# A change to a kernel

A Trainium2 kernel in raw Bass. Each change is traced through the code before it is run; then its result is given, and at the end why.

## The inputs

From the reference program:

~~~python
D_MODEL = 1024
BATCH = 1
SEQ = 512
DEPTH = 2
CTX_LEN = 256
GRID_W = 64
N_POOL_GROUPS = 4
POOL_GROUP = 128
POOL_WIDTH = N_POOL_GROUPS * POOL_GROUP
POOL_WINDOWS = (2, 4, 8, 16)
GLA_HEADS = 4
GLA_DK = 64
GLA_DV = 128
GLA_KW = GLA_HEADS * GLA_DK
GLA_VW = GLA_HEADS * GLA_DV
GATE_RANK = 16
GATE_TAU = 16.0
CHUNK = 64
D_FF = 2816
N_MOD = 9
EPS = 1e-6
OFF_K = 0
OFF_V = OFF_K + GLA_KW
OFF_AF = OFF_V + GLA_VW
OFF_AB = OFF_AF + GATE_RANK
OFF_Q = OFF_AB + GATE_RANK
OFF_R = OFF_Q + GLA_KW
OFF_POOL = OFF_R + GLA_VW
OFF_GP = OFF_POOL + POOL_WIDTH
OFF_GG = OFF_GP + D_MODEL
IN_COLS = OFF_GG + D_MODEL
kernel_name = "hybrid_pool_gla_macaron_dit"
_drawn_inputs = setup_inputs
def setup_inputs(seed: int = 0) -> dict:
    key = jax.random.key(seed)
    ks = jax.random.split(key, 24)
    f32 = jnp.float32
    L = DEPTH
    def nrm(k, shape, fan):
        return jax.random.normal(k, shape, f32) * (fan ** -0.5)
    def near_one(k, shape):
        return 1.0 + 0.02 * jax.random.normal(k, shape, f32)
    def small(k, shape, s):
        return s * jax.random.normal(k, shape, f32)
    return {
        "x": jax.random.normal(ks[0], (BATCH, SEQ, D_MODEL), f32),
        "c": jax.random.normal(ks[1], (BATCH, D_MODEL), f32),
        "ctx": jax.random.normal(ks[2], (BATCH, CTX_LEN, D_MODEL), f32),
        "c_ctx": jax.random.normal(ks[3], (D_MODEL,), f32),
        "w_mod": nrm(ks[4], (L, D_MODEL, N_MOD * D_MODEL), D_MODEL),
        "b_mod": small(ks[5], (L, N_MOD * D_MODEL), 0.02),
        "norm_w": near_one(ks[6], (L, 3, D_MODEL)),
        "ffn1_up": nrm(ks[7], (L, D_MODEL, 2 * D_FF), D_MODEL),
        "ffn1_down": nrm(ks[8], (L, D_FF, D_MODEL), D_FF),
        "w_in": nrm(ks[9], (L, D_MODEL, IN_COLS), D_MODEL),
        "w_af_up": nrm(ks[10], (L, GATE_RANK, GLA_KW), GATE_RANK),
        "b_af": small(ks[11], (L, GLA_KW), 0.1),
        "w_ab_up": nrm(ks[12], (L, GATE_RANK, GLA_KW), GATE_RANK),
        "b_ab": small(ks[13], (L, GLA_KW), 0.1),
        "gla_norm_w": near_one(ks[14], (L, GLA_DV)),
        "pool_w": nrm(ks[15], (L, N_POOL_GROUPS, POOL_GROUP, POOL_GROUP), POOL_GROUP),
        "pool_scale": near_one(ks[16], (L, POOL_WIDTH)),
        "w_br_pool": nrm(ks[17], (L, POOL_WIDTH, D_MODEL), POOL_WIDTH),
        "w_br_gla": nrm(ks[18], (L, GLA_VW, D_MODEL), GLA_VW),
        "w_out": nrm(ks[19], (L, D_MODEL, D_MODEL), D_MODEL),
        "ffn2_up": nrm(ks[20], (L, D_MODEL, 2 * D_FF), D_MODEL),
        "ffn2_down": nrm(ks[21], (L, D_FF, D_MODEL), D_FF),
        "final_norm_w": near_one(ks[22], (D_MODEL,)),
    }
def setup_inputs(seed=0):
    import zlib
    import numpy as np
    out = dict(_drawn_inputs(seed))
    spreads = {}
    factors = {'b_af': 3.124, 'b_ab': 3.597, 'gla_norm_w': 8.0, 'pool_scale': 6.014, 'final_norm_w': 2.82}
    for name, (base, spread) in spreads.items():
        noise = np.random.default_rng([zlib.crc32(name.encode()), seed]).standard_normal(out[name].shape)
        drawn = base * np.exp(spread * noise) if base else spread * noise
        out[name] = __import__('jax').numpy.asarray(drawn.astype(out[name].dtype))
    for name, factor in factors.items():
        out[name] = (out[name] * factor).astype(out[name].dtype)
    return out
~~~

## The kernel

This version passes the check below. Parts that the changes do not touch are left out, as marked.

~~~python
from contextlib import ExitStack
import numpy as np
import concourse.bass as bass
from concourse import mybir
P = 128
D = 1024
SEQ = 512
CTX = 256
NT = SEQ + CTX
DEPTH = 2
GRID_W = 64
GRID_H = SEQ // GRID_W
# ... lines 13 to 33 left out
DC = D // P
# ... lines 35 to 38 left out
MODJ = MODC // 2
START_JOBS = 2 * DC // 2
THIRDS = ((0, 8), (8, 8), (16, 6))
SQ_ADDED = DC - 2
# ... lines 43 to 59 left out
BOTH = ((0, SEQ), (SEQ, CTX))
LATENT = ((0, SEQ),)
# ... lines 62 to 85 stand in the diff
        for ffn in range(2):
            first = layer == 0 and ffn == 0
# ... lines 88 to 94 stand in the diff
                if s == len(slots) - 1:
# ... lines 96 to 103 left out
    two = lambda what, off, i: [(what, off + (2 * i + s) * P, P, 2 * i + s) for s in range(2)]
# ... lines 105 to 112 left out
def parts_of(kind, layer, what=None):
    if layer == DEPTH - 1 and (kind in ("gates", "out") or what in ("q", "r", "u")):
        return LATENT
    return BOTH
def phase_parts(ph):
    return ph["parts"]
def build(nc, t):
    plan = make_plan()
    ctx = ExitStack()
    def sem(name):
        return ctx.enter_context(nc.semaphore(name))
# ... lines 124 to 126 left out
    wraw = sb("wraw", [P, 4, DC, P])
    whi = sb("whi", [P, 2, DC, P], F32R)
    wlo = sb("wlo", [P, 2, DC, P], F32R)
# ... lines 130 to 134 left out
    gate = sb("gate", [P, 2 * DC])
# ... lines 136 to 138 left out
    rstd = sb("rstd", [P, NT])
    tok = sb("tok", [P, HEADS * NBLK])
    class Layout:
        def __init__(self):
            self.stack, self.n = ExitStack(), 0
        def __call__(self, name, shape, dt=F32):
            return self.stack.enter_context(nc.sbuf_tensor(name, shape, dt))
        def skip(self, kib, name):
            return self(name, [P, kib * 256])
        def done(self):
            self.stack.close()
    lay = Layout()
    hhi = lay("hhi", [P, DC * NT], F32R)
    hlo = lay("hlo", [P, DC * NT], F32R)
    mhi = lay("mhi", [P, DC * NT], F32R)
    mlo = lay("mlo", [P, DC * NT], F32R)
# ... lines 155 to 159 left out
    lay = Layout()
# ... lines 161 to 166 left out
    lay = Layout()
    lay.skip(96, "pad_ffn")
    ssq = lay("ssq", [P, NT])
    sq = lay("sq", [P, 2, NT])
# ... lines 171 to 173 left out
    modraw = lay("modraw", [P, 2, DC, 2 * P])
# ... lines 175 to 180 stand in the diff
    rsil = lay("rsil", [P, 4, NT])
# ... lines 182 to 194 left out
    lay = Layout()
# ... lines 196 to 205 left out
    lay = Layout()
# ... lines 207 to 209 left out
    lay = Layout()
# ... lines 211 to 213 left out
    lay = Layout()
# ... lines 215 to 217 left out
    ps = ctx.enter_context(nc.psum_tensor("ps", [P, 8 * 512], F32))
    def bank(b, c0=0, n=512):
        return ps[:, 512 * b + c0:512 * b + c0 + n]
    def pair_ps(b, s, part, rows=P):
        t0, n = part
        c = 512 * (3 * b + s) if t0 == 0 else 512 * (3 * b + 2) + CTX * s
        return ps[0:rows, c:c + n]
    w_loaded = [sem(f"w_loaded{i}") for i in range(4)]
    hi_split = sem("hi_split")
    lo_split = sem("lo_split")
    w_used = sem("w_used")
    pair_free = sem("pair_free")
# ... lines 230 to 236 left out
    set_up = sem("set_up")
# ... lines 238 to 247 left out
    mod_sum = sem("mod_sum")
# ... lines 249 to 254 stand in the diff
    bc_ready = sem("bc_ready")
    ht_ready = sem("ht_ready")
# ... lines 257 to 295 left out
    def repeat(eng, start, end, first, body):
# ... lines 297 to 301 left out
        elif end > start:
# ... lines 303 to 310 stand in the diff
    def at_least(eng, s, value):
        if not isinstance(value, int) or value > 0:
            eng.wait_ge(s, value)
# ... lines 314 to 319 left out
    class Steps:
        def __init__(self, eng, s):
            self.eng, self.s, self.n = eng, s, 0
        def link(self, ins):
            self.n += 1
            ins.then_inc(self.s, 1)
# ... lines 326 to 344 stand in the diff
    def m_base_merge(l):
        return m_base(l, 1) - DC
    def h_base(a):
        return 2 * DC * a - DC * max(0, a - (4 * DEPTH - 2)) + DC * max(0, a - (4 * DEPTH - 1))
    def follows_norm(ph):
        return ph["kind"] in ("proj", "gates") or (ph["kind"] == "up" and ph["third"] == 0)
    def second_unit(ph):
        unit = ph["unit"] + 1
        return unit, unit % 4, unit % 2
# ... lines 354 to 358 left out
        unit, misc = u0, MISC * l
        for n, units in enumerate(proj_pairs()):
# ... lines 361 to 367 left out
                outs = [(pt, pair_ps(pair % 2, s, pt)) for pt in parts_of("proj", l, what)]
# ... lines 369 to 475 left out
    def w_load_count(unit, slot4):
        return 4 * unit + (16 - 4 * slot4)
    def proj_scalar(act, steps, l, u0, p0, split_hi):
        unit, misc = u0, MISC * l
        for n, units in enumerate(proj_pairs()):
# ... lines 481 to 575 left out
        unit, misc = u0, MISC * l
        for n, units in enumerate(proj_pairs()):
# ... lines 578 to 702 left out
        buf = gates_phase(l)["pair"] % 2
# ... lines 704 to 718 left out
    with ctx:
        block = ctx.enter_context(nc.Block())
# ... lines 721 to 727 stand in the diff
                    sp.wait_ge(mod_step, DC * 2 * (job - START_JOBS - 1))
                sp.dma_start(modraw[:, buf], wm[layer][:, :, ds((job - layer * MODJ) * 2 * P, 2 * P)]
                             ).then_inc(mod_loaded[buf], 16)
            def load_unit(unit, slot, src, k, cols=P):
                at_least(sp, lo_split, unit - 3)
                sp.dma_start(wraw[:, slot, 0:k, 0:cols], src).then_inc(w_loaded[slot], 16)
# ... lines 734 to 745 left out
            for ph in plan:
# ... lines 747 to 771 left out
                for a, b, jobs in segments(ph):
                    def body(i, jobs=jobs):
                        nxt = sp.snap((i + 1) * P) if kind == "gates" else 0
                        for h in range(2):
                            for s in range(2):
# ... lines 777 to 784 left out
                                elif h == 0:
                                    src, k = w_in[:, :, ds(OFF_GP + s * D - P + nxt, P)], DC
                                else:
# ... lines 788 to 795 stand in the diff
            sp.wait_ge(stored, 16 * XBLK)
# ... lines 797 to 811 stand in the diff
                pe.wait_ge(lo_split, unit + 2)
                for n_pt, pt in enumerate(parts):
# ... lines 814 to 817 left out
                    for k, s in order:
# ... lines 819 to 821 left out
                        for w, a in ((whi, hhi), (whi, hlo), (wlo, hhi)):
                            o = pair_ps(buf, s, LATENT[0])[:, t0:t0 + n] if halves else pair_ps(buf, s, pt)
                            opens, closes = (t0 == 0, t0 > 0) if halves else (t0 == 0 or s == 0, t0 == 0 or s == 1)
                            mm = nc.tensor.matmul(
# ... lines 826 to 828 left out
                                skip_group_check=True)
# ... lines 830 to 849 stand in the diff
                for pt in parts:
# ... lines 851 to 858 stand in the diff
                    for h in range(2):
# ... lines 860 to 880 left out
            pe.wait_ge(cond_ready, 1)
# ... lines 882 to 888 stand in the diff
                    mm.then_inc(bc_ready, 1)
# ... lines 890 to 898 left out
            transpose_first_mod(START_JOBS // 2 - 1)
# ... lines 900 to 914 stand in the diff
                parts = phase_parts(ph)
# ... lines 916 to 921 left out
                for a, b, jobs in segments(ph):
                    def body(i, jobs=jobs):
                        for h in range(2):
                            pair, buf = p0 + 2 * i + h, (p0 + h) % 2
                            at_least(pe, pair_free, pair - 1)
                            if is_split_ahead(ph, i, h, 1):
# ... lines 928 to 932 left out
                                first_pair(u0, buf, norm_parts(ph), h_base(4 * l + (2 if kind == "gates" else 3 * ph["ffn"])),
                                           between, second_half(n_ph))
# ... lines 935 to 946 stand in the diff
                                if kind == "up":
                                    mm = unit_products(unit, slot, DC, hhi, hlo, outs, None)
                                elif kind == "down":
                                    wait = (m_ready, m_before + 1) if first else None
# ... lines 951 to 960 left out
                                mm.then_inc(w_used, 1)
                            if jobs:
                                mod_sums(j0 + 2 * i + h, (j0 + h) % 2)
# ... lines 964 to 971 stand in the diff
                at_least(pe, out_row, j - 1)
# ... lines 973 to 975 left out
# ... lines 976 to 985 stand in the diff
                nc.scalar.activation(sq[:, (j if isinstance(j, int) else 0) % 2, 0:c], x[:, ds(j * NT, c)],
                                     ACT.Square).then_inc(sq_ready, 1)
            def root(n, parts):
                act.wait_ge(var_ready, n + 1)
                b, nb = parts[0][0] // P, sum(pt[1] for pt in parts) // P
                nc.scalar.activation(tok[:, b:b + nb], bank(7, 256 + b, nb), ACT.Sqrt, bias=eps[:, 0:1],
                                     scale=1.0 / D).then_inc(std_ready, 1)
            def hi_chunk(i, a, l, which, parts, tmp):
# ... lines 994 to 996 left out
                sh = cond_of(parts[c]) * DEPTH * MODC + l * MODC + 3 * which * DC + j
# ... lines 998 to 1004 stand in the diff
# ... lines 1005 to 1023 left out
            for n_ph, ph in enumerate(plan):
# ... lines 1025 to 1033 left out
                for a, b, jobs in segments(ph):
                    def body(i, jobs=jobs):
                        for h in range(2):
                            pair, buf = p0 + 2 * i + h, (p0 + h) % 2
                            unit = u0 + 4 * i + 2 * h
                            for s in range(1, 3):
# ... lines 1040 to 1051 stand in the diff
                                    ins = nc.scalar.activation(stmp[:, h, pt[0]:pt[0] + pt[1]], pair_ps(buf, 0, pt), ACT.Silu)
                                ins.then_inc(silu_done, 1)
                                act.wait_ge(pair_free, pair + 1)
# ... lines 1055 to 1066 left out
                            elif kind == "gates":
                                act.wait_ge(merge_ready, DC * l + i + 1)
                                col = act.snap((i + 1) * NT)
                                nc.scalar.activation(mhi[:, ds(col - NT, c)], mf[:, 1, ds(col - NT, c)],
                                                     ACT.Copy).then_inc(mhi_done, 1)
# ... lines 1072 to 1091 stand in the diff
                act.wait_ge(out_t, j + 1)
                nc.scalar.activation(orow[:, :, j * P:(j + 1) * P], bank(j % 2).rearrange("p (b n) -> p b n", b=XBLK),
                                     ACT.Copy).then_inc(out_row, 1)
        @block.vector
        def _(dve):
            steps = Steps(dve, dve_step)
            def split_lo(unit, slot4, slot2):
                dve.wait_ge(hi_split, unit + 1)
                nc.vector.tensor_tensor(wlo[:, slot2], wraw[:, slot4], whi[:, slot2].bitcast(F32),
                                        ALU.subtract).then_inc(lo_split, 1)
            def mod_accumulate(job, buf, ks):
# ... lines 1103 to 1105 left out
                for k in ks:
                    for c in range(2):
# ... lines 1108 to 1110 left out
                        else:
                            dve.wait_ge(mod_step, 2 * DC * (job - START_JOBS) + 2 * k - 1 + c)
                            ins = nc.vector.scalar_tensor_tensor(
# ... lines 1114 to 1124 left out
            def reciprocals(n, parts):
                dve.wait_ge(std_ready, n + 1)
                b, nb = parts[0][0] // P, sum(pt[1] for pt in parts) // P
                nc.vector.reciprocal(tok[:, b:b + nb], tok[:, b:b + nb]).then_inc(rec_ready, 1)
# ... lines 1129 to 1145 left out
            def amplitudes(l, which):
                dve.wait_ge(mod_done, mod_needed(l, 3 * which + 2))
                for e in range(2):
                    sc = e * DEPTH * MODC + l * MODC + (3 * which + 1) * DC
                    steps.link(nc.vector.scalar_tensor_tensor(
                        out=amul[:, e * DC:(e + 1) * DC], in0=modv[:, sc:sc + DC], scalar=1.0,
                        in1=vecs[:, l, ROW_NORM + which * DC:ROW_NORM + (which + 1) * DC],
                        op0=ALU.add, op1=ALU.mult))
# ... lines 1154 to 1172 left out
            def norm_step(i, a, l, which, parts, tmp, factor):
                if i < DC * len(parts):
                    scaled(i, a, parts, tmp, factor)
                if i:
                    rest(i - 1, a, l, which, parts, tmp)
# ... lines 1178 to 1186 stand in the diff
            for l in range(DEPTH):
# ... lines 1188 to 1198 left out
            for n_ph, ph in enumerate(plan):
# ... lines 1200 to 1202 left out
                if kind == "proj":
                    proj_vector(dve, steps, l, u0, p0, split_lo)
                    gla_vector(dve, steps, l, u0, lambda i: norm_step(
                        i, 4 * l + 2, l, 1, parts_of("gates", l),
# ... lines 1207 to 1213 stand in the diff
                        g0 = e * DEPTH * MODC + l * MODC + w * DC
# ... lines 1215 to 1218 left out
                for a, b, jobs in segments(ph):
                    def body(i, jobs=jobs):
                        for h in range(2):
                            pair, buf = p0 + 2 * i + h, (p0 + h) % 2
# ... lines 1223 to 1231 stand in the diff
                                split_lo(unit + 2, (u0 + 2 * h + 2) % 4, u0 % 2)
                            if jobs:
                                mod_accumulate(job, (j0 + h) % 2, range(DC // 2, DC))
                            if kind == "up":
                                dve.wait_ge(silu_done, s0 + 2 * i + h + 1)
                                at_least(dve, m_ready, m0 + 2 * i + h - 1)
                                for pt in parts:
                                    ins = nc.vector.tensor_tensor(mtmp[:, h, pt[0]:pt[0] + pt[1]], pair_ps(buf, 1, pt),
# ... lines 1240 to 1245 left out
                            elif kind in ("down", "out"):
                                dve.wait_ge(w_used, unit + 2)
                                for s in range(2):
                                    n = 4 * i + 2 * h + s
                                    for t0, m in parts:
                                        e = cond_of((t0, m))
                                        ins = nc.vector.scalar_tensor_tensor(
                                            out=x[:, ds(n * NT + t0, m)], in0=pair_ps(buf, s, (t0, m)),
# ... lines 1254 to 1266 stand in the diff
                                dve.wait_ge(w_used, unit + 2)
                                dve.wait_ge(pair_free, pair)
                                for s in range(2):
                                    for t0, m in parts:
                                        v = mf[:, s, ds(i * NT + t0, m)]
                                        ins = nc.vector.tensor_tensor(v, pair_ps(buf, s, (t0, m)), v, ALU.mult)
# ... lines 1273 to 1277 left out
                                nc.vector.tensor_tensor(mlo[:, ds(i * NT, c)], mf[:, 1, ds(i * NT, c)],
                                                        mhi[:, ds(i * NT, c)].bitcast(F32),
                                                        ALU.subtract).then_inc(m_ready, 1)
# ... lines 1281 to 1299 stand in the diff
                at_least(dve, out_t, j - 1)
                nc.vector.scalar_tensor_tensor(out=htmp[:, j % 2, 0:SEQ], in0=x[:, j * NT:j * NT + SEQ],
                                               scalar=vecs[:, 1, ROW_X1 + j:ROW_X1 + j + 1], in1=ps[:, 3072:3072 + SEQ],
                                               op0=ALU.mult, op1=ALU.mult).then_inc(ht_ready, 1)
# ... lines 1304 to 1314 stand in the diff
                    "p (r c) -> p r c", c=n + w)[:, :, a:b]
# ... lines 1316 to 1326 left out
            def pool_groups(l, p0):
                pool.wait_ge(s_mix, 16 * 5 * (l + 1))
                for g, w in enumerate(WINDOWS):
# ... lines 1330 to 1357 left out
                    ins = nc.gpsimd.tensor_tensor(tokens, free, tokens, ALU.subtract)
                    if l < DEPTH - 1:
# ... lines 1360 to 1368 left out
                            steps.link(nc.gpsimd.tensor_tensor(free[:, :, a:b], sums[:, :, a:b], rec, ALU.mult))
# ... lines 1370 to 1382 stand in the diff
                    pool_groups(l, p0)
# ... lines 1384 to 1393 left out
                    for h in range(HEADS):
                        pool.wait_ge(o_used, o_before(l, h // 2) + blocks(l))
                        nc.gpsimd.tensor_tensor(rsil[:, h, 0:c], bsum[:, h, 0:c], rsil[:, h, 0:c],
# ... lines 1397 to 1407 stand in the diff
def constants():
# ... lines 1409 to 1436 left out
~~~

## The check

Each version is built for the chip and then run in the instruction-level simulator with its race detector on. The run must end, and the outputs must be finite and agree with the reference within bounds. A version can fail by a data race, a semaphore race, a deadlock, NaN or inf, wrong values, a read of memory that it has not written, or a refusal by the build. The simulator fills memory that was never written with NaN and refuses most reads of bytes that still belong to an earlier tile.

## Change 1, to the kernel above

~~~diff
--- before.py
+++ after.py
@@ -62,24 +62,19 @@
 LATENT_HALVES = ((0, SEQ // 2), (SEQ // 2, SEQ // 2))
 def make_plan():
     plan, unit, pair, job = [], 0, 0, START_JOBS
-    def add(kind, layer, pairs, ffn=0, third=0, jobs=0, units=None, parts=BOTH, half=None):
+    def add(kind, layer, pairs, ffn=0, third=0, jobs=0, units=None, parts=BOTH, ahead=None):
         nonlocal unit, pair, job
         units = 2 * pairs if units is None else units
-        plan.append(dict(kind=kind, layer=layer, ffn=ffn, third=third, unit=unit, pair=pair, parts=parts, half=half,
+        plan.append(dict(kind=kind, layer=layer, ffn=ffn, third=third, unit=unit, pair=pair, parts=parts, ahead=ahead,
                          pairs=pairs, units=units, job=job if plan else job - 2, jobs=jobs))
         unit, pair, job = unit + units, pair + pairs, job + jobs
-    def add_halves(kind, layer, ffn, halves, **more):
-        for half, part in enumerate(halves):
-            add(kind, layer, DC // 2, ffn, parts=(part,), half=half, **more)
     def add_ffn(layer, ffn, jobs):
         end = layer == DEPTH - 1 and ffn == 1
         parts = LATENT if end else BOTH
         for t, (_, n) in enumerate(THIRDS):
             add("up", layer, n, ffn, t, jobs[2 * t], parts=parts)
-            if t < len(THIRDS) - 1 or end:
-                add("down", layer, DC // 2, ffn, t, jobs[2 * t + 1], parts=parts)
-            else:
-                add_halves("down", layer, ffn, BOTH, third=t)
+            add("down", layer, DC // 2, ffn, t, jobs[2 * t + 1], parts=parts,
+                ahead=BOTH if t == len(THIRDS) - 1 and not end else None)
     left = DEPTH * MODJ - START_JOBS
     slots = [n for _, k in THIRDS for n in (k, DC // 2)]
     for layer in range(DEPTH):
@@ -88,7 +83,8 @@
             if ffn == 1:
                 add("proj", layer, 9, units=17)
                 add("gates", layer, 2 * DC, parts=parts_of("gates", layer))
-                add_halves("out", layer, 0, parts_of("out", layer) if layer < DEPTH - 1 else LATENT_HALVES)
+                add("out", layer, DC // 2, parts=parts_of("out", layer),
+                    ahead=BOTH if layer < DEPTH - 1 else LATENT_HALVES)
             jobs = []
             for s, n in enumerate(slots):
                 room = n if not first else n - 2 if s == 0 else n
@@ -175,6 +171,11 @@
     macc = lay("macc", [P, 2, 2, 2 * P])
     lay.done()
     lay = Layout()
+    lay.skip(123, "pad_more")
+    whi_more = lay("whi_more", [P, 2, DC, P], F32R)
+    wlo_more = lay("wlo_more", [P, 2, DC, P], F32R)
+    lay.done()
+    lay = Layout()
     lay.skip(48, "pad_proj")
     kq = lay("kq", [P, 4, NT])
     vt = lay("vt", [P, NBLK, VW])
@@ -249,6 +250,8 @@
     mod_done = sem("mod_done")
     sq_ready = sem("sq_ready")
     sq_used = sem("sq_used")
+    ahead_done = sem("ahead_done")
+    ahead_x = sem("ahead_x")
     var_ready = sem("var_ready")
     std_ready = sem("std_ready")
     rec_ready = sem("rec_ready")
@@ -303,8 +306,10 @@
             with eng.Fori(start, end) as i:
                 body(i)
     def segments(ph):
-        if ph is plan[-1] or ph["half"] == 1:
+        if ph is plan[-1]:
             return [(a, a + 1, False) for a in range(ph["pairs"] // 2)]
+        if ph["ahead"]:
+            return [(0, 1, False)]
         j0 = 1 if ph is plan[0] else 0
         j = j0 + ph["jobs"] // 2
         return [(a, b, w) for a, b, w in ((0, j0, False), (j0, j, True), (j, ph["pairs"] // 2, False)) if a < b]
@@ -326,19 +331,29 @@
             self.eng.wait_ge(self.s, self.n)
     def last_norm_out(ph):
         return (ph["kind"] == "down" and ph["third"] == 2) or ph["kind"] == "out"
-    for n_, ph_ in enumerate([p for p in plan if last_norm_out(p)]):
-        ph_["norm"] = n_ + 1
+    norm, sq_count, used_count, split = 1, DC, SQ_ADDED, 0
+    for ph_ in plan:
+        if last_norm_out(ph_):
+            ph_.update(norm=norm, sq=sq_count, used=used_count, split=split)
+            two = ph_["ahead"] is not None
+            norm, split = norm + 1 + two, split + two
+            sq_count, used_count = sq_count + (DC + DC // 2 if two else DC), used_count + (DC if two else SQ_ADDED)
     LAST_NORM = plan[-1]["norm"]
     def cond_of(part):
         return int(part[0] >= SEQ)
     def part_blocks(part):
         return range(part[0] // P, (part[0] + part[1]) // P)
-    def followed(ph):
-        n_ph = plan.index(ph)
-        nxt = plan[n_ph + 2 - ph["half"]]
+    def following(ph):
+        nxt = plan[plan.index(ph) + 1]
         return nxt, {"proj": 1}.get(nxt["kind"], 2 * nxt["ffn"])
     def norm_parts(nxt):
-        return LATENT_HALVES if nxt["layer"] == DEPTH - 1 and nxt["ffn"] == 1 and nxt["kind"] == "up" else phase_parts(nxt)
+        before = plan[plan.index(nxt) - 1] if nxt is not plan[0] else nxt
+        return before["ahead"] or phase_parts(nxt)
+    def tail_slots(ph, s):
+        unit = ph["unit"] + DC // 2 + s
+        return (whi, wlo, unit % 2) if s < 2 else (whi_more, wlo_more, s - 2)
+    def jobs_before(ph):
+        return min(ph["job"] + ph["jobs"], DEPTH * MODJ)
     def m_base(l, ffn, third=0):
         hidden = sum(n for _, n in THIRDS)
         return hidden * (2 * l + ffn) + DC * (l + ffn) + sum(n for _, n in THIRDS[:third])
@@ -721,7 +736,8 @@
         @block.sync
         def _(sp):
             wm = [t["w_mod"][l].rearrange("(c p) n -> p c n", p=P) for l in range(DEPTH)]
-            def load_mod(job, layer, buf):
+            def load_mod(job, layer, buf, unit):
+                at_least(sp, w_used, unit)
                 if isinstance(job, int) and job < START_JOBS + 2:
                     sp.wait_ge(mod_done, START_JOBS)
                 else:
@@ -788,8 +804,15 @@
                                     src, k = (w_pool, w_gla)[s][:, :, ds(nxt - P, P)], 4
                                 load_unit(unit, slot, src, k)
                             if jobs:
-                                load_mod(j0 + 2 * i + h, (j0 >= MODJ) * 1, (j0 + h) % 2)
+                                load_mod(j0 + 2 * i + h, (j0 >= MODJ) * 1, (j0 + h) % 2, u0)
                     repeat(sp, a, b, ph is plan[0] and a < 2, body)
+                for s in range(DC // 2 if ph["ahead"] else 0):
+                    unit = u0 + DC // 2 + s
+                    if kind == "down":
+                        src, k = down[:, f0:f0 + fk, (DC // 2 + s) * P:(DC // 2 + s + 1) * P], fk
+                    else:
+                        src, k = w_out[:, :, (DC // 2 + s) * P:(DC // 2 + s + 1) * P], DC
+                    load_unit(unit, unit % 4, src, k)
             sp.wait_ge(out_row, DC)
             for b in range(XBLK):
                 sp.dma_start(t["out"][0, b * P:(b + 1) * P, :], orow[:, b, :]).then_inc(stored, 16)
@@ -797,15 +820,19 @@
         @block.tensor
         def _(pe):
             def unit_products(unit, slot, kk, hi, lo, outs, chunk_wait):
-                pe.wait_ge(lo_split, unit + 1)
+                pe.wait_ge(hi_split, unit + 1)
                 for k in range(kk):
                     if chunk_wait is not None:
                         pe.wait_ge(chunk_wait[0], chunk_wait[1] + k)
-                    for w, a in ((whi, hi), (whi, lo), (wlo, hi)):
+                    for a in (hi, lo):
                         for (t0, n), o in outs:
-                            last = k == kk - 1 and w is wlo
-                            mm = nc.tensor.matmul(o, w[:, slot, k, :], a[:, k * NT + t0:k * NT + t0 + n],
-                                                  start=(k == 0 and w is whi and a is hi), stop=last)
+                            nc.tensor.matmul(o, whi[:, slot, k, :], a[:, k * NT + t0:k * NT + t0 + n],
+                                             start=(k == 0 and a is hi), stop=False)
+                pe.wait_ge(lo_split, unit + 1)
+                for k in range(kk):
+                    for (t0, n), o in outs:
+                        mm = nc.tensor.matmul(o, wlo[:, slot, k, :], hi[:, k * NT + t0:k * NT + t0 + n],
+                                              start=False, stop=k == kk - 1)
                 return mm
             def first_pair(unit, buf, parts, base, between=lambda n_pt: None, inside=lambda n_pt, k: None):
                 halves = parts is LATENT_HALVES
@@ -830,20 +857,20 @@
                         if n_pt == len(parts) - 1 and k == DC - 1:
                             mm.then_inc(w_used, 1)
                     between(n_pt)
-            def norm_sum(n, parts):
-                if n == 0:
-                    pe.wait_ge(set_up, 1)
+            def norm_sum(parts, used, squares):
                 blocks_in = [b for pt in parts for b in part_blocks(pt)]
-                pe.wait_ge(sq_used, SQ_ADDED * (n + 1))
+                pe.wait_ge(sq_used, used)
                 for j in range(SQ_ADDED - 1, DC):
                     if j >= SQ_ADDED:
-                        pe.wait_ge(sq_ready, DC * n + j + 1)
+                        pe.wait_ge(sq_ready, squares - DC + j + 1)
                     for b in blocks_in:
                         src = (ssq if j < SQ_ADDED else sq[:, j % 2])[:, b * P:(b + 1) * P]
                         mm = nc.tensor.matmul(bank(7, 256 + b, 1), src, ones[:, 0:1],
                                               start=(j < SQ_ADDED and b == blocks_in[0]),
                                               stop=(j == DC - 1 and b == blocks_in[-1]), skip_group_check=True)
                 mm.then_inc(var_ready, 1)
+            def norm_sum_ahead(ph, half):
+                norm_sum((ph["ahead"][half],), ph["used"] + SQ_ADDED + 2 * half, ph["sq"] + DC + half * DC // 2)
             def norm_spread(n, parts, jobs):
                 pe.wait_ge(mod_done, jobs)
                 pe.wait_ge(rec_ready, n + 1)
@@ -851,8 +878,6 @@
                     for b in part_blocks(pt):
                         mm = nc.tensor.transpose(bank(6, b * P, P), tok[:, b:b + 1].to_broadcast([P, P]), ident[:])
                 mm.then_inc(bc_ready, 1)
-            def jobs_before(ph):
-                return min(ph["job"] + ph["jobs"], DEPTH * MODJ)
             def mod_sums(job, buf):
                 pe.wait_ge(mod_step, DC * 2 * (job + 1 - START_JOBS))
                 for c in range(2):
@@ -882,7 +907,8 @@
             both = cond[:].rearrange("p (c k) -> p k c", c=2)
             for j in range(START_JOBS):
                 if j == START_JOBS // 2:
-                    norm_sum(0, BOTH)
+                    pe.wait_ge(set_up, 1)
+                    norm_sum(BOTH, SQ_ADDED, DC)
                     pe.wait_ge(rec_ready, 1)
                     for b in range(NBLK):
                         mm = nc.tensor.transpose(bank(6, b * P, P), tok[:, b:b + 1].to_broadcast([P, P]), ident[:])
@@ -900,15 +926,45 @@
             pe.wait_ge(xt_used, DC)
             def second_half(n_ph):
                 def inside(n_pt, k):
-                    if n_ph and plan[n_ph - 1]["half"] == 1:
-                        before = plan[n_ph - 1]
+                    before = plan[n_ph - 1]
+                    if n_ph and before["ahead"]:
                         if (n_pt, k) == (0, 2):
-                            norm_sum(before["norm"], before["parts"])
-                        if (n_pt, k) == (0, DC - 1):
-                            a = 4 * plan[n_ph]["layer"] + (1 if plan[n_ph]["kind"] == "proj" else 3 * plan[n_ph]["ffn"])
-                            pe.wait_ge(ht_ready, h_base(a) + DC)
-                            norm_spread(before["norm"], before["parts"], jobs_before(before))
+                            norm_sum_ahead(before, 1)
+                        if (n_pt, k) == (0, 4 if before["ahead"] is BOTH else DC - 1):
+                            if before["ahead"] is LATENT_HALVES:
+                                a = 4 * plan[n_ph]["layer"] + 3 * plan[n_ph]["ffn"]
+                                pe.wait_ge(ht_ready, h_base(a) + DC)
+                            norm_spread(before["norm"] + 1, before["ahead"][1:], jobs_before(before))
                 return inside
+            def products_ahead(ph, s, part, kk):
+                unit, p = ph["unit"] + DC // 2 + s, ph["pair"] + 2 + s // 2
+                hi, lo, slot = tail_slots(ph, s)
+                t0, n = part
+                o = pair_ps(p % 2, s % 2, part)
+                first = part is ph["ahead"][0]
+                opens = first or s % 2 == 0
+                if first:
+                    at_least(pe, pair_free, p - 1)
+                    pe.wait_ge(hi_split, unit + 1)
+                for k in range(kk):
+                    for a in (mhi, mlo):
+                        nc.tensor.matmul(o, hi[:, slot, k, :], a[:, k * NT + t0:k * NT + t0 + n],
+                                         start=(k == 0 and a is mhi and opens), stop=False, skip_group_check=True)
+                if first:
+                    pe.wait_ge(lo_split, unit + 1)
+                for k in range(kk):
+                    mm = nc.tensor.matmul(o, lo[:, slot, k, :], mhi[:, k * NT + t0:k * NT + t0 + n],
+                                          start=False, stop=(k == kk - 1 and (first or s % 2 == 1)), skip_group_check=True)
+                mm.then_inc(ahead_done if first else w_used, 1)
+            def tail(ph, kk):
+                for s in range(DC // 2):
+                    products_ahead(ph, s, ph["ahead"][0], kk)
+                products_ahead(ph, 0, ph["ahead"][1], kk)
+                norm_sum_ahead(ph, 0)
+                products_ahead(ph, 1, ph["ahead"][1], kk)
+                norm_spread(ph["norm"], ph["ahead"][:1], jobs_before(ph))
+                products_ahead(ph, 2, ph["ahead"][1], kk)
+                products_ahead(ph, 3, ph["ahead"][1], kk)
             for n_ph, ph in enumerate(plan):
                 l, kind, u0, p0, j0 = ph["layer"], ph["kind"], ph["unit"], ph["pair"], ph["job"]
                 fk = THIRDS[ph["third"]][1]
@@ -935,12 +991,6 @@
                             for s in range(2):
                                 if is_split_ahead(ph, i, h, 1):
                                     continue
-                                if ph["half"] == 1 and 2 * i + h == 1:
-                                    first = plan[n_ph - 1]
-                                    if s == 0:
-                                        norm_sum(first["norm"], first["parts"])
-                                    else:
-                                        norm_spread(first["norm"], first["parts"], jobs_before(first))
                                 unit, slot = u0 + 4 * i + 2 * h + s, (u0 + s) % 2
                                 outs = [(pt, pair_ps(buf, s, pt)) for pt in parts]
                                 first = h == 0 and s == 0
@@ -964,8 +1014,10 @@
                             if kind == "gates" and h == 0 and isinstance(i, int) and i == 0:
                                 pe.wait_ge(oy_ready, 4 * l + 3)
                     repeat(pe, a, b, peeled(ph, a), body)
+                if ph["ahead"]:
+                    tail(ph, fk if kind == "down" else DC)
                 if ph is plan[-1]:
-                    norm_sum(LAST_NORM, LATENT)
+                    norm_sum(LATENT, ph["used"] + SQ_ADDED, ph["sq"] + DC)
                     norm_spread(LAST_NORM, LATENT, DEPTH * MODJ)
             for j in range(DC):
                 pe.wait_ge(ht_ready, h_base(4 * DEPTH) + j + 1)
@@ -976,10 +1028,53 @@
         @block.scalar
         def _(act):
             steps = Steps(act, act_step)
-            def split_hi(unit, slot4, slot2):
+            def split_hi(unit, slot4, slot2, used=None):
                 act.wait_ge(w_loaded[slot4], w_load_count(unit, slot4))
-                at_least(act, w_used, unit - 1)
+                at_least(act, w_used, unit - 1 if used is None else used)
                 nc.scalar.activation(whi[:, slot2], wraw[:, slot4], ACT.Copy).then_inc(hi_split, 1)
+            def split_hi_ahead(ph, s):
+                unit = ph["unit"] + DC // 2 + s
+                hi, _, slot = tail_slots(ph, s)
+                act.wait_ge(w_loaded[unit % 4], w_load_count(unit, unit % 4))
+                if s < 2:
+                    act.wait_ge(w_used, unit - 1)
+                else:
+                    act.wait_ge(w_used, ph["unit"])
+                    act.wait_ge(mod_done, jobs_before(ph))
+                nc.scalar.activation(hi[:, slot], wraw[:, unit % 4], ACT.Copy).then_inc(hi_split, 1)
+            def square_ahead(ph, s, half):
+                t0, c = ph["ahead"][half]
+                j = DC // 2 + s
+                if half and s % 2:
+                    act.wait_ge(pair_free, ph["pair"] + 3 + s // 2)
+                else:
+                    act.wait_ge(ahead_x, 6 * ph["split"] + half * DC // 2 + s // (1 + half) + 1)
+                act.wait_ge(sq_used, ph["used"] + (j - 1 if s < 2 or half == 0 else j + 1))
+                nc.scalar.activation(sq[:, s % 2, t0:t0 + c], x[:, j * NT + t0:j * NT + t0 + c],
+                                     ACT.Square).then_inc(sq_ready, 1)
+            def tail(ph):
+                for s in range(1, DC // 2):
+                    split_hi_ahead(ph, s)
+                    if s > 1:
+                        square_ahead(ph, s - 2, 0)
+                square_ahead(ph, 2, 0)
+                square_ahead(ph, 3, 0)
+                nxt = plan[plan.index(ph) + 1]
+                unit = nxt["unit"]
+                split_hi(unit, unit % 4, unit % 2, ph["unit"] + DC // 2 + 1)
+                root(ph["norm"], ph["ahead"][:1])
+                square_ahead(ph, 0, 1)
+                square_ahead(ph, 1, 1)
+                split_hi(*second_unit(nxt), ph["unit"] + DC // 2 + 2)
+                norm_chunk(ph, 0)
+                norm_chunk(ph, 1)
+                square_ahead(ph, 2, 1)
+                norm_chunk(ph, 2)
+                square_ahead(ph, 3, 1)
+                norm_chunk(ph, 3)
+                root(ph["norm"] + 1, ph["ahead"][1:])
+                for i in range(4, 2 * DC):
+                    norm_chunk(ph, i)
             def squares(n, j, parts):
                 at_least(act, sq_used, SQ_ADDED * n + j - 1)
                 c = sum(pt[1] for pt in parts)
@@ -998,7 +1093,7 @@
                 nc.scalar.activation(hhi[:, j * NT + t0:j * NT + t0 + m], tmp(i)[:, t0:t0 + m],
                                      ACT.Identity, bias=modv[:, sh:sh + 1]).then_inc(hhi_ready, 1)
             def norm_chunk(ph, i):
-                nxt, which = followed(ph)
+                nxt, which = following(ph)
                 hi_chunk(i, 4 * nxt["layer"] + (0, 1, 3)[which], nxt["layer"], which, norm_parts(nxt),
                          lambda j: htmp[:, j % 2])
             act.dma_start(ident[:], t["const_ident"]).then_inc(s_const, 16)
@@ -1040,12 +1135,6 @@
                                 if not (isinstance(i, int) and ph is plan[-1] and 2 * i + h == ph["pairs"] - 1 and s == 2) \
                                         and not is_split_ahead(ph, i, h, s):
                                     split_hi(unit + s, (u0 + 2 * h + s) % 4, (u0 + s) % 2)
-                                if ph["half"] == 1:
-                                    first = plan[n_ph - 1]
-                                    if 2 * i + h == 1 and s == 2:
-                                        root(first["norm"], first["parts"])
-                                    if 2 * i + h >= 2 and s == 2:
-                                        norm_chunk(ph, 2 * i + h - 2)
                             if kind == "up":
                                 act.wait_ge(w_used, unit + 2)
                                 for pt in parts:
@@ -1072,20 +1161,14 @@
                             elif last_norm_out(ph):
                                 t0 = parts[0][0]
                                 for s in range(2):
-                                    k = SQ_ADDED * ph["norm"] + 4 * i + 2 * h + s
+                                    k = ph["used"] + 4 * i + 2 * h + s
                                     act.wait_ge(pair_free, pair + 1)
                                     act.wait_ge(sq_used, k - 1)
                                     nc.scalar.activation(sq[:, s, t0:t0 + c], x[:, ds((4 * i + 2 * h + s) * NT + t0, c)],
                                                          ACT.Square).then_inc(sq_ready, 1)
                     repeat(act, a, b, peeled(ph, a), body)
-                if ph["half"] == 1:
-                    split_hi(*second_unit(plan[n_ph + 1]))
-                    for i in range(2, DC):
-                        norm_chunk(ph, i)
-                        if i == DC - 3:
-                            root(ph["norm"], ph["parts"])
-                    for i in range(DC, 2 * DC):
-                        norm_chunk(ph, i)
+                if ph["ahead"]:
+                    tail(ph)
                 elif ph is plan[-1]:
                     root(LAST_NORM, LATENT)
             for j in range(DC):
@@ -1178,9 +1261,59 @@
             def two_rows(j):
                 return htmp[:, j % 2]
             def norm_chunk(ph, i):
-                nxt, which = followed(ph)
+                nxt, which = following(ph)
                 norm_step(i, 4 * nxt["layer"] + (0, 1, 3)[which], nxt["layer"], which, norm_parts(nxt), two_rows,
                           ps[:, 3072:3072 + NT])
+            def split_lo_ahead(ph, s):
+                unit = ph["unit"] + DC // 2 + s
+                hi, lo, slot = tail_slots(ph, s)
+                dve.wait_ge(hi_split, unit + 1)
+                nc.vector.tensor_tensor(lo[:, slot], wraw[:, unit % 4], hi[:, slot].bitcast(F32),
+                                        ALU.subtract).then_inc(lo_split, 1)
+            def update_ahead(ph, s, half):
+                part = t0, m = ph["ahead"][half]
+                n, p = DC // 2 + s, ph["pair"] + 2 + s // 2
+                if half:
+                    dve.wait_ge(w_used, ph["unit"] + n + 1)
+                else:
+                    dve.wait_ge(ahead_done, DC // 2 * ph["split"] + s + 1)
+                e = cond_of(part)
+                nc.vector.scalar_tensor_tensor(
+                    out=x[:, n * NT + t0:n * NT + t0 + m], in0=pair_ps(p % 2, s % 2, part),
+                    scalar=gate[:, e * DC + n:e * DC + n + 1], in1=x[:, n * NT + t0:n * NT + t0 + m],
+                    op0=ALU.mult, op1=ALU.add).then_inc(pair_free if half and s % 2 else ahead_x, 1)
+            def tail(ph):
+                nxt, which = following(ph)
+                split_lo_ahead(ph, 1)
+                split_lo_ahead(ph, 2)
+                update_ahead(ph, 0, 0)
+                split_lo_ahead(ph, 3)
+                for s in range(1, DC // 2):
+                    update_ahead(ph, s, 0)
+                amplitudes(nxt["layer"], which)
+                split_lo(nxt["unit"], nxt["unit"] % 4, nxt["unit"] % 2)
+                update_ahead(ph, 0, 1)
+                reciprocals(ph["norm"], ph["ahead"][:1])
+                update_ahead(ph, 1, 1)
+                dve.wait_ge(bc_ready, ph["norm"] + 1)
+                norm_chunk(ph, 0)
+                split_lo(*second_unit(nxt))
+                norm_chunk(ph, 1)
+                norm_chunk(ph, 2)
+                update_ahead(ph, 2, 1)
+                norm_chunk(ph, 3)
+                update_ahead(ph, 3, 1)
+                norm_chunk(ph, 4)
+                norm_chunk(ph, 5)
+                reciprocals(ph["norm"] + 1, ph["ahead"][1:])
+                norm_chunk(ph, 6)
+                norm_chunk(ph, 7)
+                dve.wait_ge(bc_ready, ph["norm"] + 2)
+                for i in range(DC, 2 * DC):
+                    norm_chunk(ph, i)
+                if which == 1:
+                    nc.vector.tensor_copy(rstd[:], ps[:, 3072:3072 + NT])
+                norm_chunk(ph, 2 * DC)
             dve.memset(ones[:], 1.0)
             dve.memset(eps[:], EPS).then_inc(set_up, 1)
             dve.wait_ge(vec_t, 1)
@@ -1207,7 +1340,7 @@
                         lambda j: mf[:, 0, (j % 2) * NT:(j % 2 + 1) * NT], rstd),
                         lambda: split_lo(*second_unit(gates_phase(l))))
                     continue
-                if (kind == "down" and ph["third"] == 0) or (kind == "out" and ph["half"] == 0):
+                if (kind == "down" and ph["third"] == 0) or kind == "out":
                     w = {"out": 5}.get(kind, 2 + 6 * ph["ffn"])
                     dve.wait_ge(mod_done, mod_needed(l, w + 1))
                     for e in range(2):
@@ -1223,9 +1356,6 @@
                             unit, job = u0 + 4 * i + 2 * h, j0 + 2 * i + h
                             if not is_split_ahead(ph, i, h, 1):
                                 split_lo(unit + 1, (u0 + 2 * h + 1) % 4, (u0 + 1) % 2)
-                            if ph["half"] == 1 and 2 * i + h == 1:
-                                first = plan[n_ph - 1]
-                                reciprocals(first["norm"], first["parts"])
                             if jobs:
                                 mod_accumulate(job, (j0 + h) % 2, range(DC // 2))
                             if not (isinstance(i, int) and ph is plan[-1] and 2 * i + h == ph["pairs"] - 1):
@@ -1254,13 +1384,6 @@
                                             scalar=gate[:, ds(e * DC + n, 1)], in1=x[:, ds(n * NT + t0, m)],
                                             op0=ALU.mult, op1=ALU.add)
                                 ins.then_inc(pair_free, 1)
-                                if ph["half"] == 1 and 2 * i + h == 1:
-                                    nxt, which = followed(ph)
-                                    amplitudes(nxt["layer"], which)
-                                    dve.wait_ge(bc_ready, plan[n_ph - 1]["norm"] + 1)
-                                    norm_chunk(ph, 0)
-                                if ph["half"] == 1 and 2 * i + h > 1:
-                                    norm_chunk(ph, 2 * i + h - 1)
                             elif h == 0:
                                 pass
                             else:
@@ -1281,19 +1404,8 @@
                             if jobs:
                                 mod_finish(job, (j0 >= MODJ) * 1)
                     repeat(dve, a, b, peeled(ph, a), body)
-                if ph["half"] == 1:
-                    nxt, which = followed(ph)
-                    split_lo(*second_unit(nxt))
-                    for i in range(3, DC):
-                        norm_chunk(ph, i)
-                        if i == DC - 2:
-                            reciprocals(ph["norm"], ph["parts"])
-                    dve.wait_ge(bc_ready, ph["norm"] + 1)
-                    for i in range(DC, 2 * DC):
-                        norm_chunk(ph, i)
-                    if which == 1:
-                        nc.vector.tensor_copy(rstd[:], ps[:, 3072:3072 + NT])
-                    norm_chunk(ph, 2 * DC)
+                if ph["ahead"]:
+                    tail(ph)
             reciprocals(LAST_NORM, LATENT)
             dve.wait_ge(bc_ready, LAST_NORM + 1)
             for j in range(DC):
@@ -1304,11 +1416,11 @@
         @block.gpsimd
         def _(pool):
             steps = Steps(pool, pool_step)
-            def add_squares(n, j, buf, parts):
+            def add_squares(j, parts, squares, used):
                 t0, c = parts[0][0], sum(pt[1] for pt in parts)
-                pool.wait_ge(sq_ready, DC * n + j + 1)
-                at_least(pool, sq_used, SQ_ADDED * n + j)
-                nc.gpsimd.tensor_tensor(ssq[:, t0:t0 + c], ssq[:, t0:t0 + c], sq[:, buf, t0:t0 + c],
+                pool.wait_ge(sq_ready, squares)
+                at_least(pool, sq_used, used - 1)
+                nc.gpsimd.tensor_tensor(ssq[:, t0:t0 + c], ssq[:, t0:t0 + c], sq[:, j % 2, t0:t0 + c],
                                         ALU.add).then_inc(sq_used, 1)
             def windows(n, w, rows):
                 view = lambda i, a, b: padded[i][:, 0:rows * (n + w)].rearrange(
@@ -1370,13 +1482,12 @@
                         ins = nc.gpsimd.tensor_tensor(src[:, None, SEQ:NT], free, src[:, None, SEQ:NT], ALU.subtract)
                     ins.then_inc(pooled, 1)
                     pool.wait_ge(pooled, 4 * l + g + 1)
-            def clear_squares(n, parts):
-                at_least(pool, var_ready, n - (1 if parts[0][0] else 0))
-                t0, c = parts[0][0], sum(pt[1] for pt in parts)
-                steps.link(nc.gpsimd.memset(ssq[:, t0:t0 + c], 0.0))
-            clear_squares(0, BOTH)
+            def clear_squares(n):
+                at_least(pool, var_ready, n)
+                steps.link(nc.gpsimd.memset(ssq[:], 0.0))
+            clear_squares(0)
             for j in range(SQ_ADDED):
-                add_squares(0, j, j % 2, BOTH)
+                add_squares(j, BOTH, j + 1, j + 1)
             for ph in plan:
                 l, kind, u0, p0 = ph["layer"], ph["kind"], ph["unit"], ph["pair"]
                 if kind == "proj":
@@ -1397,11 +1508,14 @@
                                                 ALU.mult).then_inc(oscaled, 1)
                         pool.wait_ge(oscaled, 4 * l + h + 1)
                 elif last_norm_out(ph):
-                    n = ph["norm"]
                     pool.wait_ge(w_used, u0 + 2)
-                    clear_squares(n, phase_parts(ph))
-                    for j in range(SQ_ADDED):
-                        add_squares(n, j, j % 2, phase_parts(ph))
+                    clear_squares(ph["norm"])
+                    for j in range(DC // 2 if ph["ahead"] else SQ_ADDED):
+                        add_squares(j, phase_parts(ph), ph["sq"] + j + 1, ph["used"] + j + 1)
+                    for half in range(2 if ph["ahead"] else 0):
+                        for s in range(2):
+                            add_squares(DC // 2 + s, (ph["ahead"][half],), ph["sq"] + DC // 2 * (1 + half) + s + 1,
+                                        ph["used"] + DC // 2 + 2 * half + s + 1)
 _INS = ["x", "c", "ctx", "c_ctx", "w_mod", "b_mod", "norm_w", "ffn1_up", "ffn1_down", "w_in", "w_af_up", "b_af",
         "w_ab_up", "b_ab", "gla_norm_w", "pool_w", "pool_scale", "w_br_pool", "w_br_gla", "w_out",
         "ffn2_up", "ffn2_down", "final_norm_w"]
~~~

### Trace

1. Hunks in order.
 - Plan: the "down" third 2 and "out" half-phases merge into one phase with `ahead`.
 - Layout: `whi_more`, `wlo_more` at a 123 KiB skip, 8 KiB each. Semaphores: `ahead_done`, `ahead_x`.
 - `segments`: an `ahead` phase runs one trip. Counters: `norm`, `sq`, `used`, `split`. Helpers: `following`, `norm_parts`, `tail_slots`.
 - Sync: `load_mod` waits `w_used`; four tail loads go to `wraw`.
 - Tensor: `unit_products` is reordered; `norm_sum` is reparametrised; `products_ahead` and `tail` write banks 0-5; norms use banks 6 and 7.
 - Scalar: `split_hi_ahead`, `square_ahead`, `tail`.
 - Vector: `split_lo_ahead`, `update_ahead`, `tail`.
 - Pool: `add_squares` and `clear_squares` are recounted.

2. Units. With DC = 8, `segments` gives (0,1), so the body covers u0..u0+3 and the tail u0+4..u0+7. Scalar's body loop `for s in range(1, 3)` at h=1 splits u0+3 and u0+4, so the tail starting at s=1 is right. Vector also splits u0+4 in the body. Tail units s=0,1 use `whi[unit % 2]`; s=1 waits `w_used` u0+4, so u0+3 has left that slot. Units s=2,3 use the extra buffers. Next phase: unit u0+8 waits `w_used` u0+5, u0+9 waits u0+6, which frees their slots. Counts close.

3. Does `unit_products` read `whi` or `wlo` early? It waits `hi_split` before the `whi` products and `lo_split` before the `wlo` ones. A unit finishes before the next starts, so the next unit's `start` in the shared context bank clears bits only, with no group left open. It closes.

4. Extra weight buffers. `modraw` is 16 KiB and the two new buffers total 16 KiB; the exact address rests on left-out lines. Scalar waits `mod_done, jobs_before(ph)` before writing, and later `load_mod` calls wait `w_used` at the next phase's u0, after the tail. In "out", Scalar has already waited `w_used` u0+4, which follows products waiting on `m_ready`, so the merge is over. Overlaps with proj buffers filled by left-out lines cannot be checked; no finding follows.

5. Squares. An `ahead` phase gives `sq_ready` 4 + 4 + 4 = 12 = `DC + DC // 2`, and `sq_used` 4 + 2 + 2 = 8 = DC. Pool half 0 waits sq+5, sq+6; half 1 sq+9, sq+10, matching Scalar's order. `norm_sum_ahead` waits `used` 6 and 8, then squares sq+7, sq+8 and sq+11, sq+12. Reuse of `sq[:, 0]` in half 1 by s=2 waits used+7, exactly the add of s=0. It closes.

6. `ahead_x`: four first-half updates plus s=0 and s=2 of the second half give 6 per phase. `square_ahead(0,1)` waits 5, `square_ahead(2,1)` waits 6; odd s waits `pair_free` p0+3, p0+4. Matches.

7. Is there a cycle? Tensor's `norm_sum_ahead(ph, 0)` needs first-half squares only. `norm_spread` needs Vector's `reciprocals`, after `update_ahead(0,1)` (`w_used` u0+5, already issued) and `split_lo(nxt)`. The latter needs Scalar's `split_hi(nxt)`, which waits `w_used` u0+5, and a load that waits `lo_split` u0+5. In the next phase, `norm_sum_ahead(before, 1)` sits at k=2, needing chunks 0 and 1. Scalar does chunks 0..3 and then `root`; Vector's chunk 5 needs Scalar's chunk 4, after that root. The spread at k=4 then gets `rec_ready`. For latent halves k=7 waits `ht_ready` +8, which Vector reaches first. No cycle.

8. Accumulation bits in the second part. `pair_ps` puts any part with t0 != 0 at `512 * (3 * b + 2) + CTX * s`. Thus s=0 takes columns 0-255 and s=1 columns 256-511 of one bank, 3b+2. `opens = first or s % 2 == 0` starts only s=0, clearing bits over the whole bank; s=1 finds clear bits and overwrites, then accumulates. Values are right.

9. Who reads that bank meanwhile? The body's Vector code waits `w_used, unit + 2`, so both members of a pair are finished before either is read. The tail differs. Tensor runs `products_ahead(ph, 0, ph["ahead"][1], kk)`, `norm_sum_ahead(ph, 0)`, `products_ahead(ph, 1, ph["ahead"][1], kk)`. Vector's `update_ahead(ph, 0, 1)` does `dve.wait_ge(w_used, ph["unit"] + n + 1)` with n=4, that is u0+5, met by s=0 alone. It then reads `pair_ps(p % 2, 0, part)` in bank 3b+2.
 The s=1 products write columns 256-511 of that bank on all partitions. With `first` false, `products_ahead` waits on nothing.

10. Does the norm sum between them order it? Its waits are `sq_used` used+6 and `sq_ready` up to sq+8, all from first-half updates. `update_ahead(0,1)` comes later on Vector, after `amplitudes` and `split_lo(nxt)`, and its `ahead_x` is awaited only by Scalar for half 1. So nothing orders the s=1 writes against the read. On a likely schedule, Tensor starts s=1 once the square of s=3 lands, while Scalar's `split_hi` and Vector's `split_lo` take a short while and the read then falls among the s=1 products.

11. The second pair has the same gap: `products_ahead(ph, 2, ...)` is followed at once by `products_ahead(ph, 3, ...)`, while `update_ahead(ph, 2, 1)` waits only u0+7. With latent halves, part (256, 256) also lands in bank 3b+2, so all `ahead` phases share it.

12. Does disjointness in columns save it? The Trainium skill's PSUM page states that a Tensor write and a Vector read of one bank and quadrant at once collide even at disjoint columns. The code itself respects this elsewhere: for `LATENT_HALVES` it keeps `pe.wait_ge(ht_ready, h_base(a) + DC)` before spreading into the other half of bank 6, whereas `BOTH` uses banks 6 and 7 and needs no wait.

13. Other bank uses in the tail: first-part updates read bank 3b+s, owned by one unit, and writes to a reused pair wait `pair_free, p - 1`. Bank 7's columns from 256 are read after `var_ready`. These close.

14. Weighing: counts, slots and waits agree, and the arithmetic stays right. The fault that stands is the unordered Vector read of bank 3b+2 against the next unit's Tensor writes, first met in the first "down" tail. The forecast is a PSUM bank conflict, reported as a data race. The remaining doubt is whether the detector judges disjoint columns of one bank by bank or by bytes, and how the timing falls.

Verdict before the run: it fails with a data race (chance of passing: 36 in 100).

### Result

The version failed with a data race.

~~~text
PsumBankConflict: PSUM bank conflict (core 0): DVE READ(ps) and the earlier PE WRITE(ps) both use PSUM bank 2, partitions 0-31, and nothing orders them: the earlier instruction is PE instruction #3398 and engine DVE is only synchronized with PE instructions through #3380.
Prior Instruction I-3840 :  PE Matmult out=[dt.float32@ps_set+1280:[[4096, 128], [1, 256]]] in=[dt.float32r@mlo_set+2048:[[6144, 128], [1, 256]], dt.float32r@whi_set+1280:[[2048, 128], [1, 128]]] start_tensor_calc=False stop_tensor_calc=False tile_size=(128, 128) tile_position=(0, 0) 
Current Instruction I-16611 : DVE TensorScalarPtr wait:S[w_used]>=65 out=[dt.float32@x_set+3584:[[6144, 128], [1, 256]]] in=[dt.float32@ps_set+1024:[[4096, 128], [1, 256]], dt.float32@gate_set+12:[[16, 128], [1, 1]], dt.float32@x_set+3584:[[6144, 128], [1, 256]]] op0=AluOpType.mult reverse0=False op1=AluOpType.add reverse1=False apply_transpose=False is_tensor_scalar_addr=False is_scalar_tensor_tensor=True is_tensor_tensor_scan=False negate_second_output=False  update:S[ahead_x]++1
~~~

## Trying a fix

Steps 9 to 11 found it. Bank 2 is 3b+2; `w_used` 65 is u0+5. The DVE reads `ps_set+1024` while PE writes unit 65's chunk k=2 at `ps_set+1280`. Even-s second-part updates must await both units; the one line in `update_ahead` mends both pairs.

~~~diff
--- before.py
+++ after.py
@@ -1275,5 +1275,5 @@
                 n, p = DC // 2 + s, ph["pair"] + 2 + s // 2
                 if half:
-                    dve.wait_ge(w_used, ph["unit"] + n + 1)
+                    dve.wait_ge(w_used, ph["unit"] + n + 2 - s % 2)
                 else:
                     dve.wait_ge(ahead_done, DC // 2 * ph["split"] + s + 1)
~~~

Even updates now wait `w_used` u0+6 and u0+8, odd ones the same counts, so no product into bank 3b+2 is left unordered. No cycle arises: the s=1 products need only first-half squares, and those of s=2 and s=3 follow a spread whose reciprocals need u0+6. The next reuse waits `pair_free`. The remaining risk is a hidden fault, above all the space under `whi_more`, which rests on left-out lines. Chance of passing: 76 in 100.

The patched version passed the check.

The run confirms that the one changed wait in `update_ahead` leaves no conflict in the simulator; the patched version was not run on a chip. It cures the fault and gives up the overlap of each even second-part update with the odd unit's products. The cause's "must await both units" says too much: a Tensor wait on `ahead_x` before each odd unit's second-part products would order them too. The pair s=2 and s=3 had raised no message of its own. No other printed place needs mending.

## Why change 1 failed

The deciding rule is in the message and in the Trainium skill's PSUM page: two engines on one bank and quadrant need ordering, even at disjoint columns. Before the change, the body's wait `w_used, unit + 2` meant that both units of a pair were finished before either was read. On a chip an overlap raises `PSUM_COLLISION` and spoils the read; how often it would overlap was not run.

The trace in hindsight. The forecast was right. Steps 8 to 10 decided it and hold. The message settles step 14's doubt: between two engines the checker judges by bank and quadrant, not by bytes. Step 10's likely schedule was a guess that the finding did not need. Step 11's second place, s=2 against s=3, was not reported; the patched line orders it too. Steps 4 and 7 rested partly on left-out lines for buffer addresses and for where `inside` is called; the patched version keeps that code and ends cleanly in the simulator.

To carry over. When a two-unit product phase is changed so that each unit's result is read as soon as that unit finishes, check whether the next unit's matmuls write the same PSUM bank and quadrant with nothing ordering them against the read: disjoint columns do not separate TensorE from VectorE.
